# A change to a kernel

A Trainium2 kernel in raw Bass. Each change is traced through the code before it is run; then its result is given, and at the end why.

## The inputs

From the reference program:

~~~python
D_MODEL = 1024
BATCH = 1
SEQ = 128
DEPTH = 2
DEC_BATCH = 1
DEC_SEQ = 512
PAST_LEN = 128
GRID_W = 64
N_EVEN = (DEPTH + 1) // 2
N_ODD = DEPTH // 2
HA_HEADS = 4
HA_DK = 128
HA_DV = 128
HA_W = HA_HEADS * HA_DK
CHUNK = 32
MLA_HEADS = 8
MLA_DN = 64
MLA_DR = 32
MLA_DV = 64
MLA_Q_RANK = 384
MLA_KV_RANK = 256
ROPE_BASE = 10000.0
Q_BLOCK = 128
AB_IN = 5 * HA_W + MLA_Q_RANK + MLA_KV_RANK + MLA_DR
AB_OUT = HA_HEADS * HA_DV + MLA_HEADS * MLA_DV
AB_SPLITS = (HA_W, 2 * HA_W, 3 * HA_W, 4 * HA_W, 5 * HA_W, 5 * HA_W + MLA_Q_RANK, 5 * HA_W + MLA_Q_RANK + MLA_KV_RANK)
SC_W = 512
SC_K = 3
CF_W = 512
CF_K = 31
CD_IN = 3 * SC_W + 2 * CF_W
CD_OUT = SC_W + CF_W
CD_SPLITS = (SC_W, 2 * SC_W, 3 * SC_W, 3 * SC_W + CF_W)
N_GROUPS = 4
EXP_PER_GROUP = 8
N_EXPERTS = N_GROUPS * EXP_PER_GROUP
EXP_FF = 128
TOP_K = 2
ALPHA = (2.0 * DEPTH) ** 0.25
BETA = (8.0 * DEPTH) ** -0.25
LN_EPS = 1e-5
RMS_EPS = 1e-6
F32 = jnp.float32
~~~

The reference program's inputs, by name, type and shape:

~~~text
x_prompt: float32 [1, 128, 1024]
x_sample: float32 [1, 512, 1024]
state_hgrn_fwd: float32 [1, 1, 4, 128, 128]
state_hgrn_bwd: float32 [1, 1, 4, 128, 128]
cache_mla_ckv: float32 [1, 1, 128, 256]
cache_mla_krope: float32 [1, 1, 128, 32]
c: float32 [1, 1024]
c_ctx: float32 [1024]
mod_w: float32 [2, 1024, 6144]
mod_b: float32 [2, 6144]
ln_g: float32 [2, 2, 1024]
ln_b: float32 [2, 2, 1024]
ab_w_in: float32 [1, 1024, 3232]
ab_w_out: float32 [1, 1024, 1024]
hgrn_lb_logits: float32 [2, 2, 512]
hgrn_norm_g: float32 [1, 128]
mla_q_norm_g: float32 [1, 384]
mla_w_uq: float32 [1, 384, 768]
mla_kv_norm_g: float32 [1, 256]
mla_w_ukv: float32 [1, 256, 1024]
cd_w_in: float32 [1, 1024, 2560]
cd_w_out: float32 [1, 1024, 1024]
sc_conv_w: float32 [1, 3, 512]
cf_conv_w: float32 [1, 31, 512]
cf_conv_b: float32 [1, 512]
cf_ln_g: float32 [1, 512]
cf_ln_b: float32 [1, 512]
moe_w_group: float32 [2, 1024, 4]
moe_w_expert: float32 [2, 1024, 32]
moe_w_gate: float32 [2, 32, 1024, 128]
moe_w_up: float32 [2, 32, 1024, 128]
moe_w_down: float32 [2, 32, 128, 1024]
~~~

## The kernel

This version passes the check below. Parts that the changes do not touch are left out, as marked.

~~~python
import concourse.bass as bass
from concourse import mybir
from contextlib import ExitStack
import numpy as np
D = 1024
KD = D // 128
NT = 5
NLAT = 512
NTOK = 640
CH = 32
HA, DK = 4, 128
MH, DN, DR, DV = 8, 64, 32, 64
QR, KVR = 384, 256
AB_IN = 5 * 512 + QR + KVR + DR
NE, NG, EG, FF = 32, 4, 8, 128
# ... lines 16 to 24 left out
NEXTRA = 4 * (((2 * NTOK) // (SL + 1) + 3) // 4)
# ... lines 26 to 28 left out
CONST_COLS = [("ident", 128), ("sel", 2), ("pidx", 1), ("mask_f", 128), ("mask_b", 128), ("tri", 128), ("ones", 192),
              ("iota", 128), ("reset", 160), ("perm", 128), ("cos", 512), ("sin", 512),
              ("first_slot", 32), ("extra_slot", 32), ("block_part", 32),
              ("pair_id", NCOL), ("iota_h", 128), ("scan_g", 20), ("scan_t", 160), ("quads", NEXTRA // 4)]
# ... lines 33 to 38 left out
NCONST = _at
def constants():
# ... lines 41 to 46 left out
    put("ident", slice(None), np.eye(128))
# ... lines 48 to 50 left out
    put("ones", slice(None), 1.0)
# ... lines 52 to 75 left out
    put("quads", slice(None), 4 * np.arange(NEXTRA // 4)[None, :])
# ... lines 77 to 81 left out
MOD_STEP = {5 * p + t: 4 * p + i for p in range(4) for i, t in enumerate((0, 1, 2, 4)) if p or t}
# ... lines 83 to 91 left out
def fill_groups():
    names = []
    for step in FILL_AT:
        for piece in step[0] + step[1]:
            name = piece[:-1] if piece[0] in ("fb", "fbc") else piece
            if name not in names:
                names.append(name)
    return {name: n for n, name in enumerate(names)}
CD_ORDER = (3, 4, 1, 2, 0)
CD_BEHIND = {(0, 1): [("mean",)], (0, 2): [("var", 0), ("var", 1)]}
TAP_ROUNDS = (7, 4, 2)
# ... lines 103 to 110 stand in the diff
        if l == 0:
            g += [(kind, 0, c) for kind, c in FIRST_MODS]
        if l == 0:
            g.append(("xT", 0, 0))
            for t in range(NT):
                g.append(("cq", t))
                if t == 0:
                    g.append(("xT", 0, 1))
                if t + 2 < NT:
                    g.append(("xT", 0, t + 2))
                g.append(("nT", t - 1 if t else NT))
                if t:
                    g.append(("v", t - 2 if t > 1 else 4))
# ... lines 124 to 129 left out
            for n, (p, t) in enumerate(steps):
                if n + 1 < len(steps):
                    g += both("s", *steps[n + 1])
                if n in KEY_STEP:
                    g.append(("kN", KEY_STEP[n]))
                if n in QUERY_STEP:
                    g.append(("qN", QUERY_STEP[n]))
                if n in (4, 5):
                    g.append(("qR" if n == 4 else "qP", 1))
                g += both("pt", p, t)
                if n in MOD_STEP:
                    g.append(("mod",) + ATTN_MODS[MOD_STEP[n]])
                if n - 1 in MOD_STEP and mod_result(*ATTN_MODS[MOD_STEP[n - 1]]):
                    g.append(mod_result(*ATTN_MODS[MOD_STEP[n - 1]]))
            for c in range(2):
                for j in range(4):
                    g.append(("hq", c, j))
                    if (c, j) == (0, 0):
                        g.append(("o", 3, 4))
                    if (c, j) in PROJ_MODS:
                        g.append(("mod",) + PROJ_MODS[c, j])
# ... lines 151 to 155 left out
                    g += [("cd", c, j)] + CD_BEHIND.get((c, j), [])
        for kind, t in OUT_ORDER:
            if kind != "oaT":
                g.append((kind, l, t))
# ... lines 160 to 167 stand in the diff
    ACT = mybir.ActivationFunctionType
    AX = mybir.AxisListType
    GROUP = psum_groups()
    FILL = fill_groups()
    ctx = ExitStack()
    with ctx:
        def sb(name, shape, dt=f32):
            return ctx.enter_context(nc.sbuf_tensor(name, shape, dt))
        def sem(name):
            return ctx.enter_context(nc.semaphore(name))
        C = sb("consts", [128, NCONST])
# ... lines 179 to 182 left out
        GR = sb("gate_rows", [128, 2048])
# ... lines 184 to 215 left out
        RI = sb("extra_pairs", [128, 1], i32)
        IXG = sb("gather_now", [128, 2], i32)
        IXY = sb("scatter_now", [128, 2], i32)
        PS = ctx.enter_context(nc.psum_tensor("ps", [128, 4, 1024], f32))
        def const(name, rows=slice(0, 128)):
            a, b = COFF[name]
            return C[rows, a:b]
        ident = const("ident")
# ... lines 224 to 226 left out
        YD = nc.dram_tensor("expert_rows", [2 * NTOK, D], f32).ap()
        slot_full = [sem(f"slot_full{i}") for i in range(4)]
        slot_free = [sem(f"slot_free{i}") for i in range(4)]
# ... lines 230 to 246 left out
        fill_full, fill_free = sem("fill_full"), sem("fill_free")
# ... lines 248 to 254 left out
        rt_hot, d_lnb, wr_folded, rows_ready = sem("rt_hot"), sem("d_lnb"), sem("wr_folded"), sem("rows_ready")
# ... lines 256 to 265 left out
        def moe_sems(l):
            names = ["xw0", "xw1", "xwd0", "xwd1", "g0", "g1", "t", "xa", "xv", "gu", "sg", "hid", "ht", "hc",
                     "down", "ya", "yv", "s0", "s1", "s_ix", "pool_passed", "x_slot"]
# ... lines 269 to 271 left out
        pair_down = [sem(f"pair_down{i}") for i in range(4)]
        gathered = [sem(f"gathered{i}") for i in (2, 3)]
        d_r5 = sem("d_r5")
        z_ready, y_half = sem("z_ready"), sem("y_half")
# ... lines 276 to 303 stand in the diff
            return bank(b)
        def pair_bank(u):
            return bank(2 + u % 2)
        def result_bank(u, half):
            return bank(4 + 2 * (u % 2) + half)
        def at_least(eng, which, value):
            if not isinstance(value, int) or value > 0:
                eng.wait_ge(which, value)
# ... lines 312 to 392 left out
        GATE_ROW, NORM_ROWS = GR[0:1, :], GR[32:33, :]
# ... lines 394 to 417 left out
        WITEM["rows",] = {"last": ("xT", 0, NT - 1)}
        def item(name, s, last, parts):
            words_in[s] += 16 * len(parts)
            WITEM[name] = {"slot": s, "value": words_in[s], "parts": parts, "last": last, "before": in_slot[s]}
            in_slot[s] = name
            items.append(name)
# ... lines 424 to 441 left out
        for a, (l, c) in enumerate(ATTN_MODS):
# ... lines 443 to 458 left out
        for n, c in enumerate(CD_ORDER):
# ... lines 460 to 466 left out
        def weights(pe, *name):
            it = WITEM[name]
            pe.wait_ge(w_full[it["slot"]], it["value"])
            return slot3(it["slot"])
        NP0 = NE // 2
# ... lines 472 to 483 left out
        def _(sp):
            sp.dma_start(C[:, 0:NFIRST], A["consts"][:, 0:NFIRST]).then_inc(d_const, 16)
# ... lines 486 to 493 left out
            def load_parts(l):
                for i in range(2):
                    sp.wait_ge(d_mr[i], 64 * (4 * l + 4))
                at_least(sp, d_mod, MOD_DMAS * l)
# ... lines 498 to 512 left out
            def load_item(n):
# ... lines 514 to 516 left out
                for dst, src in it["parts"]:
                    sp.dma_start(dst, src).then_inc(w_full[it["slot"]], 16)
# ... lines 519 to 532 left out
            for l in range(2):
                m = MS[l]
                lo, hi = (0, N_ITEMS0) if l == 0 else (N_ITEMS0, len(items))
                for n in range(lo, hi):
# ... lines 537 to 552 left out
                    if n == 5:
                        sp.dma_start(X[:, 1:4, :], xs[:, 1:4, :]).then_inc(d_x[1], 16)
                        sp.dma_start(X[:, 4, :], A["x_prompt"][0]).then_inc(d_x[1], 16)
                        sp.dma_start(C[:, NFIRST:NCONST], A["consts"][:, NFIRST:NCONST]).then_inc(d_const_b, 16)
                    if items[n] == ("wo", 1, 0):
                        load_folds(1)
                    if n == N_ITEMS0 + 2:
                        sp.wait_ge(d_mod, MOD_DMAS * 2)
                        emptied(sp, "gate", 0, 1)
# ... lines 562 to 567 left out
                if l == 0:
# ... lines 569 to 572 left out
                    sp.wait_ge(fill_full, len(FILL))
# ... lines 574 to 579 left out
                for u in range(NP0):
# ... lines 581 to 583 left out
                    at_least(sp, m["down"], u - 3)
# ... lines 585 to 588 left out
                quads = sp.value_load(RI[0:1, 0:1], min_val=0, max_val=NEXTRA // 4)
                with sp.If(quads > 0):
                    with sp.Fori(0, quads) as j:
# ... lines 592 to 606 left out
        def _(pool):
# ... lines 608 to 649 left out
            for l in range(2):
# ... lines 651 to 683 left out
                def second_norm_rows():
                    pool.wait_ge(x_ready, 10 * l + 5)
                    filled(pool, "xT", 1, 2)
                    pool.dma_start(LNR[:, 0, :], A["ln_g"][l, 1].partition_broadcast(128)).then_inc(d_lnb, 16)
                    pool.dma_start(LNR[:, 1, :], A["ln_b"][l, 1].partition_broadcast(128)).then_inc(d_lnb, 16)
# ... lines 689 to 697 left out
                pool.dma_start(GATE_ROW, MODD[l, 3:4].rearrange("i g c -> i (g c)")).then_inc(d_r5, 16)
                if l:
                    pool.dma_start(NORM_ROWS[:, 0:1024], A["ln_g"][l, 1:2, :]).then_inc(d_lnb, 16)
                    pool.dma_start(NORM_ROWS[:, 1024:2048], A["ln_b"][l, 1:2, :]).then_inc(d_lnb, 16)
                for u in range(NP0):
# ... lines 703 to 707 left out
                    if u < NP0 - 2:
                        gather(u % 4, TIY[:, 0, u + 4:u + 5])
                    pool.wait_ge(m["ya"], u + 1)
                    pool.wait_ge(m["yv"], u + 1)
                    if u in (NP0 - 4, NP0 - 3):
                        pool.sem_inc(m["x_slot"], 1)
                    at_least(pool, m[f"s{par}"], 16 * (u // 2))
                    scatter(par, TIY[:, 1, u:u + 1])
                pool.wait_ge(rt_ready, l + 1)
                quads = pool.value_load(RI[0:1, 0:1], min_val=0, max_val=NEXTRA // 4)
                with pool.If(quads > 0):
                    with pool.Fori(0, quads) as j:
                        for u in range(2):
                            pool.wait_ge(m["t"], j * 2 + (NP0 + u + 1))
                            pool.wait_ge(m[f"g{u}"], j * 16 + 4 * NP0 + 16)
                            pool.sem_inc(m["pool_passed"], 1)
                            column(IXG[:, u:u + 1], 0, j * 2 + (NP0 + u + 2), j * 4 + (2 * u + 1))
                            gather(u, IXG[:, u:u + 1])
                            pool.wait_ge(m[f"s{u}"], j * 16 + 8 * NP0)
                            pool.sem_inc(m["pool_passed"], 1)
                            column(IXY[:, u:u + 1], 1, j * 2 + (NP0 + u), j * 4 + (2 * u + 2))
                            pool.wait_ge(m["ya"], j * 2 + (NP0 + u + 1))
                            pool.wait_ge(m["yv"], j * 2 + (NP0 + u + 1))
                            pool.sem_inc(m["x_slot"], 1)
                            scatter(u, IXY[:, u:u + 1])
                pool.wait_ge(m["s0"], quads * 16 + 8 * NP0)
                pool.wait_ge(m["s1"], quads * 16 + 8 * NP0)
                pool.wait_ge(m["g0"], quads * 16 + (4 * NP0 + 16))
                pool.wait_ge(m["g1"], quads * 16 + (4 * NP0 + 16))
                pool.sem_inc(moe_done, 1)
                if l == 0:
                    second_norm_rows()
                    pool.wait_ge(d_lnb, 32)
                    filled(pool, "xT", 1, 4)
# ... lines 742 to 747 left out
        def _(act):
# ... lines 749 to 754 left out
            def h_evac0(t):
                g = 0 if t < 4 else 1
                filled(act, "xT", 0, t)
                for k in range(4):
                    ins = A_(HT[:, k, t * 128:t * 128 + 128], ps("xT", 0, t)[:, k * 128:k * 128 + 128], ACT.Identity,
                             bias=MC[:, 0, 0, k, g:g + 1], scale=MC[:, 0, 1, k, g:g + 1])
                release(ins, "xT", 0, t)
# ... lines 762 to 779 left out
            for i, (a, b) in enumerate(((0, 1), (0, 0), (1, 0))):
# ... lines 781 to 790 left out
                    ins = A_(HT[:, k, t * 128:t * 128 + 128], ps("xT", 1, t)[:, k * 128:k * 128 + 128], ACT.Identity,
                             bias=MC[:, 1, 0, k, g:g + 1], scale=MC[:, 1, 1, k, g:g + 1])
# ... lines 793 to 898 left out
            def turned_keys(i):
# ... lines 900 to 902 left out
                A_(KTT[:, i % 2, :], bank(1)[:, 0:256], ACT.Copy).then_inc(h_turned, 1)
# ... lines 904 to 934 left out
            for i in range(20):
# ... lines 936 to 943 left out
                if d == 0:
                    t = n
                    act.wait_ge(ho_full, i + 1)
                    A_(HO[:, t, 256 * hp:256 * hp + 256], bank(2)[:, 0:256], ACT.Copy).then_inc(ho_free, 1)
# ... lines 948 to 965 left out
            for l in range(2):
                m = MS[l]
                if l == 1:
# ... lines 969 to 995 left out
                    for c in CD_ORDER:
                        f = ACT.Sigmoid if c == 4 else ACT.Copy
                        for j in range(4):
# ... lines 999 to 1011 left out
                            elif c == 2:
                                release(A_(SQ[:, j, 0:640], src[:, 0:640], f), "cd", c, j)
                            elif c == 4:
# ... lines 1015 to 1038 left out
                def turned(n0, u):
                    act.wait_ge(m["t"], n0 + (u + 1))
                    at_least(act, m["gu"], n0 + (u - 1))
                    A_(XGT[:, u % 2, 0:512], turned_bank(0), ACT.Copy).then_inc(m["xa"], 1)
                def pairs(n0, s0, count):
                    turned(n0, 0)
                    for u in range(count):
                        act.wait_ge(m["gu"], n0 + (u + 1))
                        at_least(act, m["hid"], n0 + (u - 1))
# ... lines 1048 to 1051 left out
                        at_least(act, m[f"s{u % 2}"], s0 + 16 * (u // 2))
                        A_(ZT[:, u % 2, 0:512], result_bank(u, 0), ACT.Copy).then_inc(m["ya"], 1)
                emptied(act, "tb", l)
                pairs(0, 0, NP0)
                act.wait_ge(rt_ready, l + 1)
                quads = act.value_load(RI[0:1, 0:1], min_val=0, max_val=NEXTRA // 4)
                with act.If(quads > 0):
                    with act.Fori(0, quads) as j:
                        pairs(j * 2 + NP0, j * 16 + 8 * NP0, 2)
# ... lines 1061 to 1064 left out
                broadcast("gate", R5)
                if l:
                    broadcast("norm", LNR)
# ... lines 1068 to 1082 left out
        def _(dve):
# ... lines 1084 to 1118 left out
            def h_evac0(t):
                g = 0 if t < 4 else 1
                filled(dve, "xT", 0, t)
                for k in range(4, KD):
                    ins = V.tensor_scalar(HT[:, k, t * 128:t * 128 + 128], ps("xT", 0, t)[:, k * 128:k * 128 + 128],
# ... lines 1124 to 1151 left out
            for k in range(2):
                for t in range(NT):
                    ins = V.tensor_scalar(PAY[:, k, t:t + 1], const("pidx"), 128.0 * t + k * NTOK + 1.0, None, ALU.add)
# ... lines 1155 to 1176 left out
            cosr, sinr = const("cos"), const("sin")
# ... lines 1178 to 1271 left out
            def out_add(i):
# ... lines 1273 to 1277 left out
                V.tensor_tensor(dst, bank(2)[:, 0:256], dst, ALU.add).then_inc(ho_free, 1)
# ... lines 1279 to 1303 left out
            for i in range(20):
# ... lines 1305 to 1307 left out
                mask = const("mask_f" if d == 0 else "mask_b").bitcast(i32).unsqueeze(1).to_broadcast([128, 2, 128])
# ... lines 1309 to 1311 left out
                V.copy_predicated(SC[:, d, i % 2, :, :], mask,
                                  bank(0)[:, 0:256].rearrange("p (h t) -> p h t", h=2)).then_inc(h_masked, 1)
# ... lines 1314 to 1316 left out
                for step in range(4):
                    j = step if d == 0 else 3 - step
                    for hh in range(2):
                        at = 20 * hh + t * 4 + j
                        nxt = ST[:, i % 2, hh, step, :] if step < 3 else CAR[:, i % 3, hh, :]
                        ins = V.scalar_tensor_tensor(out=nxt, in0=state_before(i, n, step, hh), scalar=HE[:, u % 2, at:at + 1],
                                                     in1=bank(4 + j)[:, hh * 128:hh * 128 + 128], op0=ALU.mult, op1=ALU.add)
                        if step == 3 and hh == 1:
                            ins.then_inc(h_state, 1)
                        elif hh == 1:
# ... lines 1327 to 1333 left out
                if u < 3:
                    if n == 0:
                        chunk_sums(u + 1)
                    elif n == 1:
                        decay_arguments(u + 1)
                    elif n == 2:
                        decayed_rows(u + 1)
                    elif n == 3:
                        carried_rows(u + 1)
                elif n >= 2:
# ... lines 1344 to 1365 left out
            def gated_convolutions():
# ... lines 1367 to 1369 left out
                def gate(j):
# ... lines 1371 to 1391 left out
                for j in range(4):
                    gate(j)
# ... lines 1394 to 1437 left out
            for l in range(2):
# ... lines 1439 to 1448 left out
                    dve.wait_ge(cd_out, 8)
                def expert_rows(t):
                    b, g = t % 2, (0 if t < 4 else 1)
                    if t >= 2:
# ... lines 1453 to 1458 stand in the diff
                    dve.wait_ge(ln_shift, 10 * l + t + 1)
                    filled(dve, "lg", l, t)
                    release(V.scalar_tensor_tensor(out=LG[:, t, :], in0=ps("lg", l, t)[:, 0:36], scalar=RSD[:, t, 1:2],
                                                   in1=LGADD[:, 0, g, :], op0=ALU.mult, op1=ALU.add), "lg", l, t)
# ... lines 1463 to 1465 left out
                def fold_router():
# ... lines 1467 to 1477 left out
                    for i, dst in enumerate((WRX, WBX)):
# ... lines 1479 to 1482 left out
                    for i, src in enumerate((WBX, WRX)):
# ... lines 1484 to 1491 left out
                def choose(t0, n):
# ... lines 1493 to 1495 left out
                    first_best(LG[:, ts, 0:4], n, 4, const("scan_g")[:, 0:4 * n], gm[:, ts], of(2, 4), of(2, 4, 20),
# ... lines 1497 to 1503 left out
                    reset32 = const("reset")[:, 0:32 * n]
# ... lines 1505 to 1507 left out
                for t in range(NT):
# ... lines 1509 to 1513 left out
                    if t < 4:
# ... lines 1515 to 1528 left out
                        expert_rows(t)
                        if t == 0:
                            fold_router()
                    else:
# ... lines 1533 to 1543 left out
                            dve.wait_ge(z_ready, 6 * l + t + half + 1)
                            chain(V.bn_stats(ST6[:, b, half, :], ZT[:, b, w]))
                            if half == 0:
                                logits(2)
                                choose(0, 3)
# ... lines 1549 to 1554 stand in the diff
                def by_tile(a):
                    return a.rearrange("p (t e) -> p t e", t=NT)
                def by_expert(a):
                    return a.rearrange("p (e t) -> p t e", t=NT)
                chain(V.tensor_tensor(by_expert(TAKEN), by_tile(RT[:, 3, :]), by_tile(RT[:, 4, :]), ALU.add))
                V.tensor_tensor_scan(UPTO, const("scan_t"), TAKEN, 0.0, ALU.mult, ALU.add).then_inc(rt_mask, 1)
                H4 = HOT.rearrange("p i s -> p (i s)")[:, 0:320].rearrange("p (k t e) -> p k t e", k=2, t=NT)
                M4 = RT[:, 3:5, :].rearrange("p k (t e) -> p k t e", t=NT)
                H3 = H4.rearrange("p k t e -> p (k t) e")
# ... lines 1564 to 1570 stand in the diff
                chain(V.tensor_reduce(BASE, H3, AX.X, ALU.add))
                filled(dve, "ct", l)
                rank, total = ps("ct", l)[:, 0:160], ps("ct", l)[:, 512:544]
                chain(V.tensor_scalar(NXM[:, 0:32], total, 1.0 / SL, MAGIC, ALU.mult, ALU.add))
                chain(V.tensor_scalar(NXB[:, 1:33], NXM[:, 0:32], -MAGIC, 0.0, ALU.add, ALU.max))
                chain(V.tensor_tensor_scan(XE[:, 0:32], const("ones")[:, 0:32], NXB[:, 0:32], 0.0, ALU.mult, ALU.add))
                chain(V.scalar_tensor_tensor(out=XB[:, 0:32], in0=XE[:, 0:32], scalar=float(SL), in1=const("extra_slot"), op0=ALU.mult, op1=ALU.add))
# ... lines 1578 to 1589 left out
                chain(V.tensor_tensor(PAIR, SLOTM.unsqueeze(2).to_broadcast([128, 2 * NT, NCOL]),
                                      const("pair_id").unsqueeze(1).to_broadcast([128, 2 * NT, NCOL]), ALU.is_equal))
                PAY10 = PAY[:, :, :].rearrange("p k t -> p (k t)")
                for i in range(2 * NT):
                    V.tensor_scalar(HOT[:, i, :], const("iota_h"), INPAIR[:, i:i + 1], PAY10[:, i:i + 1], ALU.is_equal,
# ... lines 1595 to 1605 left out
                def extra_blocks():
                    chain(V.tensor_tensor(XI[:, 0:32], XE[:, 0:32], NXB[:, 1:33], ALU.add))
                    chain(V.tensor_tensor(RS[:, 8, 0:NEXTRA // 4], XI[:, 31:32].to_broadcast([128, NEXTRA // 4]), const("quads"), ALU.is_gt))
                    chain(V.tensor_reduce(RS[:, 7, 0:1], RS[:, 8, 0:NEXTRA // 4], AX.X, ALU.add))
                    chain(V.tensor_copy(RI[:, :], RS[:, 7, 0:1]))
                    chain(V.tensor_tensor(EXW, XI[:, 0:32].unsqueeze(1).to_broadcast([128, NEXTRA, NE]),
                                          const("iota")[:, 0:NEXTRA].unsqueeze(2).to_broadcast([128, NEXTRA, NE]), ALU.is_le))
                    chain(V.tensor_reduce(EXF, EXW, AX.X, ALU.add))
                    V.tensor_scalar(EXI[:, :], EXF, float(NE - 1), None, ALU.min).then_inc(rt_ready, 1)
                def weights_of_pairs():
# ... lines 1616 to 1621 left out
                    for k in range(2):
                        for t in range(NT):
                            V.tensor_scalar(pair_diagonal(k * NT + t), ident, W12[:, k, t:t + 1], None, ALU.mult).then_inc(pair_diag, 1)
                def turned(n0, u):
                    dve.wait_ge(m["t"], n0 + (u + 1))
                    at_least(dve, m["gu"], n0 + (u - 1))
                    V.tensor_copy(XGT[:, u % 2, 512:1024], turned_bank(1)).then_inc(m["xv"], 1)
                def pairs(n0, s0, count):
                    turned(n0, 0)
                    for u in range(count):
                        dve.wait_ge(m["sg"], n0 + (u + 1))
                        at_least(dve, m["ht"], n0 + (u - 1))
                        V.tensor_tensor(HID[:, u % 2, :], pair_bank(u)[:, 128:256], SG[:, u % 2, :], ALU.mult).then_inc(m["hid"], 1)
                        dve.wait_ge(m["ht"], n0 + (u + 1))
                        at_least(dve, m["down"], n0 + (u - 1))
# ... lines 1637 to 1640 left out
                        at_least(dve, m[f"s{u % 2}"], s0 + 16 * (u // 2))
                        V.tensor_copy(ZT[:, u % 2, 512:1024], result_bank(u, 1)).then_inc(m["yv"], 1)
                        if count == NP0 and u == 2:
                            extra_blocks()
                        if count == NP0 and u == 4:
                            weights_of_pairs()
                pairs(0, 0, NP0)
                dve.wait_ge(rt_ready, l + 1)
                quads = dve.value_load(RI[0:1, 0:1], min_val=0, max_val=NEXTRA // 4)
                with dve.If(quads > 0):
                    with dve.Fori(0, quads) as j:
                        pairs(j * 2 + NP0, j * 16 + 8 * NP0, 2)
# ... lines 1653 to 1663 left out
                emptied(dve, "gate", l, 1)
                def mixed_rows(t, done):
                    q, g = 10 * l + 5 + t, (0 if t < 4 else 1)
                    b = q % 2
                    filled(dve, "ys", l, t)
                    release(V.tensor_tensor(ZT[:, b, :], ps("ys", l, t), R5[:, g, :], ALU.mult), "ys", l, t)
                    emptied(dve, "ys", l, t)
                    return V.scalar_tensor_tensor(out=ZT[:, b, :], in0=X[:, t, :], scalar=ALPHA, in1=ZT[:, b, :],
                                                  op0=ALU.mult, op1=ALU.add, accum_out=done)
                def final_rows(t):
# ... lines 1674 to 1676 left out
                    emptied(dve, "norm", 1, 1)
# ... lines 1678 to 1682 left out
                if l == 0:
# ... lines 1684 to 1691 left out
                    filled(dve, "xT", 1, 4)
                    for k in range(4, KD):
                        ins = V.tensor_scalar(HT[:, k, 512:640], ps("xT", 1, 4)[:, k * 128:k * 128 + 128],
# ... lines 1695 to 1705 left out
        def _(pe):
            T = nc.tensor
            def mod_product(l, c):
                weights(pe, "mod", l, c)
                open_group(pe, "mod", l, c)
                w = slot3(WITEM[("mod", l, c)]["slot"])[:, 0:4096].rearrange("p (k n) -> p k n", k=8)
# ... lines 1712 to 1716 left out
            def mod_turn(l, c):
                emptied(pe, "mod", l, c)
                open_group(pe, "modb", l, c)
                for b in range(4):
                    ins = T.matmul(ps("modb", l, c)[:, 2 * b:2 * b + 2], MR[:, c % 2, b * 128:b * 128 + 128],
                                   const("sel"), start=True, stop=True)
# ... lines 1723 to 1725 left out
            def x_turn0(t):
                pe.wait_ge(d_x[0 if t == 0 else 1], 16 if t == 0 else 32)
                at_least(pe, h_half, t if t > 1 else 0)
                open_group(pe, "xT", 0, t)
                for k in range(KD):
                    ins = T.transpose(ps("xT", 0, t)[:, k * 128:k * 128 + 128], X[:, t, k * 128:k * 128 + 128], ident)
                close_group(ins, "xT", 0, t)
            def turn_normed(t):
                if t < NT:
                    pe.wait_ge(norm_ready, t + 1)
                    at_least(pe, cq_turned, t)
# ... lines 1737 to 1741 left out
                if t < NT:
                    for r in range(3):
                        T.transpose(ps("nT", t)[:, r * 128:r * 128 + 128], src[:, r * 128:r * 128 + 128], ident)
                rows = CQ[:, t, QR:672] if t < NT else CC
                for r in range(2):
                    T.transpose(ps("nT", t)[:, 512 + r * 128:640 + r * 128], rows[:, r * 128:r * 128 + 128], ident)
                for j in range(4):
                    ins = T.matmul(ps("nT", t)[32 * j:32 * j + 32, 768:896], rows[:, KVR:288], ident, start=True, stop=True)
                close_group(ins, "nT", t)
            def mixed_sum(l, t):
                pe.wait_ge(d_y[t], 32 * (l + 1))
                open_group(pe, "ys", l, t)
                for k in range(2):
                    for b in range(2):
                        c = slice(512 * b, 512 * b + 512)
                        ins = T.matmul(ps("ys", l, t)[:, c], pair_diagonal(k * NT + t), YB[k][:, t, c],
                                       start=(k == 0), stop=(k == 1))
                close_group(ins, "ys", l, t)
            def x_turn1(t):
                pe.wait_ge(ln_normed, NT + t + 1)
                open_group(pe, "xT", 1, t)
                for k in range(KD):
                    ins = T.transpose(ps("xT", 1, t)[:, k * 128:k * 128 + 128], X[:, t, k * 128:k * 128 + 128], ident)
                close_group(ins, "xT", 1, t)
            def broadcast_row(kind, l, h, ones, row):
                open_group(pe, kind, l, h)
                for b in range(2):
                    at = 1024 * h + 512 * b
                    ins = T.matmul(ps(kind, l, h)[:, 512 * b:512 * b + 512], ones, row[:, at:at + 512], start=True, stop=True)
                close_group(ins, kind, l, h)
# ... lines 1772 to 1785 stand in the diff
                open_group(pe, *name)
                for a, b in ((0, 512), (512, 640)):
                    if b == 640 and name[0] == "cd":
                        emptied(pe, "xT", 1, 4)
# ... lines 1790 to 1819 left out
            T.matmul(v[:, 192:288], V1[:, :], C[0:96, 0:96], start=True, stop=True)
            T.matmul(v[:, 16:60], V2[:, :], C[0:44, 0:44], start=True, stop=True)
            close_group(T.matmul(v[:, 64:188], V3[:, :], C[0:124, 0:124], start=True, stop=True), "vec")
# ... lines 1823 to 1826 left out
            wa, wb = w8(weights(pe, "cqa")), w8(slot3(WITEM[("cqb",)]["slot"]), AB_IN - 3072)
            uq = slot3(WITEM[("uq",)]["slot"])[:, 0:2304].rearrange("p (k n) -> p k n", k=3)
            ukv = slot3(WITEM[("ukv",)]["slot"])[:, 1280:3328].rearrange("p (k n) -> p k n", k=2)
# ... lines 1830 to 1842 left out
            for t in range(NT):
                emptied(pe, "xT", 0, t)
# ... lines 1845 to 1854 left out
            perm = const("perm")
# ... lines 1856 to 1872 left out
            def query_columns(name, heads, columns):
                n = 128 // len(heads)
                open_group(pe, *name)
                for a, b in ((0, 512), (512, 640)):
                    for r in range(3):
                        for i, h in enumerate(heads):
# ... lines 1879 to 1911 left out
            def weighted_values(n, out):
# ... lines 1913 to 1916 left out
                for j, kb in enumerate(blocks):
# ... lines 1918 to 1922 left out
            def turn_weights(n):
                p, t = divmod(n, NT)
                for i in range(2):
# ... lines 1926 to 1931 left out
                    for j in range(len(key_blocks(t))):
                        ins = T.transpose(ps("pt", h, t)[:, j * 128:j * 128 + 128], PB[n % 2][i][:, j * 128:j * 128 + 128], ident)
# ... lines 1934 to 1976 left out
            def scores_keys(i):
# ... lines 1978 to 1984 left out
                at_least(pe, h_masked, i)
                for hh in range(2):
                    ins = T.matmul(bank(0)[:, hh * 128:hh * 128 + 128], k[:, hh, tc], q[:, hh, tc], start=True, stop=True)
                ins.then_inc(hs_full, 1)
                at_least(pe, h_turned, i)
                for hh in range(2):
                    ins = T.transpose(bank(1)[:, hh * 128:hh * 128 + 128], k[:, hh, tc], ident)
                ins.then_inc(hk_full, 1)
            def chunk_products(i):
# ... lines 1994 to 1997 left out
                at_least(pe, h_state, i)
                for hh in range(2):
                    h = 2 * hp + hh
                    for j in range(4):
                        r = slice(32 * j, 32 * j + 32)
                        ins = T.matmul(bank(4 + j)[:, hh * 128:hh * 128 + 128], KTT[r, i % 2, hh * 128:hh * 128 + 128],
                                       HV[r, t, h * 128:h * 128 + 128], start=True, stop=True)
                ins.then_inc(hd_full, 1)
            def mixed_outputs(i):
# ... lines 2007 to 2013 left out
                at_least(pe, ho_free, i)
                o, q = bank(2), by_head(q_tilde(u))
# ... lines 2016 to 2025 left out
            def filler(piece):
                kind = piece[0]
                if kind == "fb":
# ... lines 2029 to 2032 left out
                    for k in range(4 * part, 4 * part + 4):
                        ins = T.matmul(bank(3), w[:, k, j * 128:j * 128 + 128], HT[:, k, 0:512], start=(k == 0), stop=(k == KD - 1))
                    if part:
                        close_group(ins, "fb", j)
                elif kind == "fbc":
# ... lines 2038 to 2041 left out
                    for j in (2 * part, 2 * part + 1):
                        for k in range(KD):
                            ins = T.matmul(bank(3)[:, j * 128:j * 128 + 128], w[:, k, j * 128:j * 128 + 128], HT[:, k, 512:640],
# ... lines 2045 to 2047 left out
                else:
# ... lines 2049 to 2051 left out
                    for k in range(KD):
                        ins = T.matmul(bank(3)[:, 0:256], HT[:, k, t * 128:t * 128 + 128], w[:, k, 256 * half:256 * half + 256],
# ... lines 2054 to 2071 left out
            pe.wait_ge(fill_free, len(FILL))
            def gated_turn(t):
                pe.wait_ge(o_ready, 4 - t if t < 4 else 5)
                open_group(pe, "oaT", t)
                for j in range(4):
                    ins = T.transpose(ps("oaT", t)[:, j * 128:j * 128 + 128], HO[:, t, j * 128:j * 128 + 128], ident)
# ... lines 2078 to 2080 left out
            for l in range(2):
                m = MS[l]
                if l == 1:
                    for t in range(4):
                        emptied(pe, "xT", 1, t)
                    def column_sums(name, src, b):
                        return [T.matmul(ps(*name)[:, (b * 512 if name[0] == "mean" else 0):(b * 512 if name[0] == "mean" else 0) + 328],
                                         const("ones")[:, 0:128], src[:, j, b * 328:b * 328 + 328], start=(j == 0), stop=(j == 3))
# ... lines 2089 to 2104 left out
                def turn_rows(t):
                    open_group(pe, "hT", l, t)
                    for k in range(KD):
                        if k == 0 or (k == 4 and t == 4):
                            pe.wait_ge(z_ready, 6 * l + t + 1 + k // 4)
                        ins = T.transpose(ps("hT", l, t)[:, k * 128:k * 128 + 128], ZT[:, t % 2, k * 128:k * 128 + 128], ident)
# ... lines 2111 to 2122 left out
                for kind, t in OUT_ORDER:
                    if (kind, t) in IN_LAST_TILE:
                        continue
# ... lines 2126 to 2128 left out
                    elif kind == "y":
                        if l == 0:
                            emptied(pe, "oaT", t)
                        if l == 1 and t == 0:
                            first_out(w0, w1)
                            continue
# ... lines 2135 to 2137 left out
                    elif kind == "ab":
                        pe.wait_ge(d_mod, MOD_DMAS * 2 + 64 * (l + 1))
                        open_group(pe, "ab", l, t)
                        close_group(T.matmul(ps("ab", l, t)[:, 0:32], MR[0:32, 0, 0:128], C[0:32, 0:32], start=True, stop=True),
                                    "ab", l, t)
                    elif kind == "bias":
                        pe.wait_ge(wr_folded, 6 * (l + 1))
                        open_group(pe, "bias", l, t)
                        ins = T.matmul(ps("bias", l, t)[:, 0:144], const("ones")[:, 0:128], FOLDED.rearrange("p i g n -> p (i g n)"),
                                       start=True, stop=True)
                        close_group(ins, "bias", l, t)
                    elif kind == "hT":
# ... lines 2150 to 2152 left out
                def keep_clock(i, count):
                    name = ("clock", l, i)
                    open_group(pe, *name)
                    for k in range(count):
                        ins = T.matmul(ps(*name)[:, 0:512], ident, C[:, 0:512], start=True, stop=True)
                        if k == count - 2:
                            close_group(ins, *name)
                    release(ins, *name)
                keep_clock(0, 3)
                open_group(pe, "ct", l)
                T.matmul(ps("ct", l)[:, 512:544], const("ones")[:, 0:128], const("block_part"), start=True, stop=False)
                pe.wait_ge(rt_mask, l + 1)
                T.matmul(ps("ct", l)[:, 512:544], const("ones")[:, 0:128], RT[:, 5, :].rearrange("p (e t) -> p e t", t=NT)[:, :, NT - 1],
# ... lines 2166 to 2179 stand in the diff
                for t in range(1, NT):
                    emptied(pe, "lg", l, t)
                emptied(pe, "ct", l)
                emptied(pe, "tb", l)
                def turn(n0, u, b, landed, value):
                    pe.wait_ge(landed, value)
                    at_least(pe, m["xa"], n0 + u)
                    at_least(pe, m["xv"], n0 + u)
                    rows = XG[b].rearrange("s (p k) -> s k p", k=KD)
                    for k in range(KD):
                        ins = T.transpose(turned_bank(k // 4)[:, (k % 4) * 128:(k % 4) * 128 + 128], rows[:, k, :], ident)
                    ins.then_inc(m["t"], 1)
                def gate_up(n0, u, at_pair):
                    pe.wait_ge(m["xa"], n0 + (u + 1))
                    pe.wait_ge(m["xv"], n0 + (u + 1))
                    at_least(pe, m["hc"], n0 + (u - 1))
# ... lines 2196 to 2202 left out
                def turn_hidden(n0, u):
                    pe.wait_ge(m["hid"], n0 + (u + 1))
                    T.transpose(pair_bank(u)[:, 256:384], HID[:, u % 2, :], ident).then_inc(m["ht"], 1)
                def down(n0, u, at_pair):
                    pe.wait_ge(m["hc"], n0 + (u + 1))
                    at_least(pe, m["ya"], n0 + (u - 1))
                    at_least(pe, m["yv"], n0 + (u - 1))
# ... lines 2210 to 2221 left out
                for u in range(NP0):
# ... lines 2223 to 2225 left out
                    if u + 1 < NP0:
# ... lines 2227 to 2231 left out
                quads = pe.value_load(RI[0:1, 0:1], min_val=0, max_val=NEXTRA // 4)
                with pe.If(quads > 0):
                    with pe.Fori(0, quads) as j:
                        n0 = j * 2 + NP0
                        def slot_of_extra(u):
                            return u
                        def extra_turn(u):
                            turn(n0, u, u, m[f"g{u}"], j * 16 + (4 * NP0 + 16))
                        extra_turn(0)
                        for u in range(2):
                            pe.wait_ge(m[f"xw{u}"], j * 64 + 64)
                            gate_up(n0, u, slot_of_extra)
                            if u == 0:
                                extra_turn(1)
# ... lines 2246 to 2251 stand in the diff
_INS = ['x_prompt', 'x_sample', 'state_hgrn_fwd', 'state_hgrn_bwd', 'cache_mla_ckv', 'cache_mla_krope', 'c', 'c_ctx',
        'mod_w', 'mod_b', 'ln_g', 'ln_b', 'ab_w_in', 'ab_w_out', 'hgrn_lb_logits', 'hgrn_norm_g', 'mla_q_norm_g',
        'mla_w_uq', 'mla_kv_norm_g', 'mla_w_ukv', 'cd_w_in', 'cd_w_out', 'sc_conv_w', 'cf_conv_w', 'cf_conv_b',
        'cf_ln_g', 'cf_ln_b', 'moe_w_group', 'moe_w_expert', 'moe_w_gate', 'moe_w_up', 'moe_w_down']
# ... lines 2256 to 2272 left out
~~~

## The check

Each version is built for the chip and then run in the instruction-level simulator with its race detector on. The run must end, and the outputs must be finite and agree with the reference within bounds. A version can fail by a data race, a semaphore race, a deadlock, NaN or inf, wrong values, a read of memory that it has not written, or a refusal by the build. The simulator fills memory that was never written with NaN and refuses most reads of bytes that still belong to an earlier tile.

## Change 1, to the kernel above

~~~diff
--- before.py
+++ after.py
@@ -103,8 +103,8 @@
 OUT_ORDER = [("y", 0), ("oaT", 4), ("ab", 0), ("y", 1), ("hT", 0), ("y", 2), ("bias", 0), ("hT", 1), ("lg", 0), ("y", 3), ("hT", 2), ("lg", 1),
              ("y", 4), ("hT", 3), ("lg", 2), ("lg", 3), ("hT", 4), ("lg", 4)]
 IN_LAST_TILE = [("hT", 3), ("lg", 2)]
-COMBINE_ORDER = [[("gate", 0), ("gate", 1), ("ys", 0), ("ys", 1), ("ys", 2), ("xT", 0), ("ys", 3), ("xT", 1), ("ys", 4), ("xT", 2), ("xT", 3), ("xT", 4)],
-                 [("gate", 0), ("gate", 1), ("ys", 0), ("norm", 0), ("norm", 1)] + [("ys", t) for t in range(1, NT)]]
+COMBINE_ORDER = [[("slot", 0), ("gate", 0), ("gate", 1), ("ys", 0), ("ys", 1), ("ys", 2), ("xT", 0), ("ys", 3), ("xT", 1), ("ys", 4), ("xT", 2), ("xT", 3), ("xT", 4)],
+                 [("slot", 0), ("gate", 0), ("gate", 1), ("norm", 0), ("norm", 1)] + [("ys", t) for t in range(NT)]]
 def psum_groups():
     g = [("vec",)]
     for l in range(2):
@@ -160,8 +160,17 @@
             elif l == 0:
                 g.append((kind, t))
         g += [("clock", l, 0), ("ct", l), ("clock", l, 1), ("tb", l), ("clock", l, 2)]
-        g += [(kind, 1 if kind == "xT" else l, t) for kind, t in COMBINE_ORDER[l]]
-    return {name: n for n, name in enumerate(g)}
+        for kind, t in COMBINE_ORDER[l]:
+            g.append((kind, t) if kind == "slot" else (kind, 1 if kind == "xT" else l, t))
+    where, used, slot = {}, [0] * 4, 0
+    for name in g:
+        if name[0] == "slot":
+            slot = name[1]
+            continue
+        where[name] = (slot, used[slot])
+        used[slot] += 1
+        slot = (slot + 1) % 4
+    return where
 def build(nc, A, O):
     f32, i32, bf16 = mybir.dt.float32, mybir.dt.int32, mybir.dt.bfloat16
     ALU = mybir.AluOpType
@@ -276,28 +285,27 @@
         def ps(*name):
             if name in FILL:
                 return bank(3)
-            return PS[:, GROUP[name] % 4, :]
+            return PS[:, GROUP[name][0], :]
         def open_group(pe, *name):
             if name in FILL:
                 at_least(pe, fill_free, FILL[name])
                 return
-            n = GROUP[name]
-            if n >= 4:
-                pe.wait_ge(slot_free[n % 4], n // 4)
+            slot, uses = GROUP[name]
+            at_least(pe, slot_free[slot], uses)
         def close_group(ins, *name):
-            ins.then_inc(fill_full if name in FILL else slot_full[GROUP[name] % 4], 1)
+            ins.then_inc(fill_full if name in FILL else slot_full[GROUP[name][0]], 1)
         def filled(eng, *name):
             if name in FILL:
                 eng.wait_ge(fill_full, FILL[name] + 1)
             else:
-                eng.wait_ge(slot_full[GROUP[name] % 4], GROUP[name] // 4 + 1)
+                eng.wait_ge(slot_full[GROUP[name][0]], GROUP[name][1] + 1)
         def release(ins, *name):
-            ins.then_inc(fill_free if name in FILL else slot_free[GROUP[name] % 4], 1)
+            ins.then_inc(fill_free if name in FILL else slot_free[GROUP[name][0]], 1)
         def emptied(eng, *name):
             if name in FILL:
                 eng.wait_ge(fill_free, FILL[name] + 1)
             else:
-                eng.wait_ge(slot_free[GROUP[name] % 4], GROUP[name] // 4 + 1)
+                eng.wait_ge(slot_free[GROUP[name][0]], GROUP[name][1] + 1)
         def bank(b):
             return PS[:, b // 2, (b % 2) * 512:(b % 2) * 512 + 512]
         def turned_bank(b):
@@ -1453,6 +1461,10 @@
                         dve.wait_ge(d_hst[b], 16 * ((3 if b == 0 else 2) * l + (t - 2) // 2 + 1))
                     dve.wait_ge(ln_normed, 10 * l + t + 1)
                     chain(V.tensor_tensor(HB[:, b, :], X[:, t, :], R4[:, g, :], ALU.mult))
+                    if t < 4:
+                        shifted_rows(t)
+                def shifted_rows(t):
+                    b, g = t % 2, (0 if t < 4 else 1)
                     V.tensor_tensor(HB[:, b, :], HB[:, b, :], R3[:, g, :], ALU.add).then_inc(h_ready, 1)
                 def logits(t):
                     g = 0 if t < 4 else 1
@@ -1549,6 +1561,7 @@
                         V.bn_aggr(MV[:, b, :], ST6[:, b, :, :]).then_inc(ln_var, 1)
                         scale_shift(q)
                 logits(3)
+                expert_rows(4)
                 logits(4)
                 choose(3, 2)
                 TAKEN, UPTO = RT[:, 0, :], RT[:, 5, :]
@@ -1564,7 +1577,7 @@
                 D4 = GROUP_GAP.rearrange("p (t g) -> p t g", t=NT)
                 V.tensor_tensor(D4, gl, gm.unsqueeze(2).to_broadcast([128, NT, 4]), ALU.subtract).then_inc(rt_exp_in, 1)
                 V.tensor_tensor(ex, m2, m1, ALU.subtract).then_inc(rt_exp_in, 1)
-                expert_rows(4)
+                shifted_rows(4)
                 V.memset(NXB[:, 0:1], 0.0)
                 chain(V.tensor_tensor(H4.rearrange("p k t e -> p (k t) e"), M4.rearrange("p k t e -> p (k t) e"),
                                       const("first_slot").unsqueeze(1).to_broadcast([128, 2 * NT, NE]), ALU.mult))
@@ -1772,14 +1785,10 @@
             def combine(l):
                 pe.wait_ge(pair_diag, 2 * NT * (l + 1))
                 for kind, t in COMBINE_ORDER[l]:
+                    if kind == "slot" or kind in ("gate", "norm"):
+                        continue
                     if kind == "ys":
                         mixed_sum(l, t)
-                    elif kind == "gate":
-                        pe.wait_ge(d_r5, 16 * (l + 1))
-                        broadcast_row(kind, l, t, const("ones")[0:1, 0:128], GATE_ROW)
-                    elif kind == "norm":
-                        pe.wait_ge(d_lnb, 64)
-                        broadcast_row(kind, l, t, const("ones")[32:33, 0:128], NORM_ROWS)
                     else:
                         x_turn1(t)
             def project_cm(name, w, col):
@@ -2166,14 +2175,14 @@
                          start=False, stop=True)
                 T.matmul(ps("ct", l)[:, 0:160], const("ones")[:, 0:128], RT[:, 5, :], start=True, stop=False)
                 close_group(T.matmul(ps("ct", l)[:, 0:160], const("tri"), RT[:, 0, :], start=False, stop=True), "ct", l)
-                keep_clock(1, 4)
+                keep_clock(1, 8)
                 open_group(pe, "tb", l)
                 for i in range(2 * NT):
                     pe.wait_ge(rt_hot, 2 * NT * l + i + 1)
                     ins = T.matmul(ps("tb", l)[:, 0:NCOL], HOT[:, i, :], PAIR[:, i, :],
                                    start=(i == 0), stop=(i == 2 * NT - 1))
                 close_group(ins, "tb", l)
-                keep_clock(2, 5)
+                keep_clock(2, 7)
                 emptied(pe, "hT", l, 4)
                 for i in range(3):
                     emptied(pe, "clock", l, i)
@@ -2246,6 +2255,18 @@
                             turn_hidden(n0, u)
                             pe.wait_ge(m[f"xwd{u}"], j * 32 + 32)
                             down(n0, u, slot_of_extra)
+                pe.wait_ge(d_r5, 16 * (l + 1))
+                for h in range(2):
+                    broadcast_row("gate", l, h, const("ones")[0:1, 0:128], GATE_ROW)
+                pe.wait_ge(m["ya"], quads * 2 + NP0)
+                pe.wait_ge(m["yv"], quads * 2 + NP0)
+                if l:
+                    pe.wait_ge(d_lnb, 64)
+                    for h in range(2):
+                        broadcast_row("norm", l, h, const("ones")[32:33, 0:128], NORM_ROWS)
+                else:
+                    for k in range(5):
+                        T.matmul(bank(6), ident, C[:, 0:512], start=True, stop=True)
                 pe.wait_ge(moe_done, l + 1)
                 combine(l)
     return nc
~~~

### Trace

1. Hunks in order.
- `COMBINE_ORDER` gains `("slot", 0)` in both layers, and in layer 1 `norm` moves before `ys 0`.
- `psum_groups` returns `(slot, uses)` per name instead of a running number.
- `ps`, `open_group`, `close_group`, `filled`, `release` and `emptied` use that pair with `slot_full` and `slot_free`.
- `expert_rows` is split. Its add becomes `shifted_rows`, called inside for t < 4. For tile 4 the multiply moves before `logits(4)`, and the add takes the old place.
- `combine` skips `slot`, `gate` and `norm`.
- `keep_clock(1, 4)` becomes 8 and `keep_clock(2, 5)` becomes 7.
- After the expert loop, PE now issues the gate rows (PSUM slots 0, 1). It then waits for `ya` and `yv`. Layer 1 next issues the norm rows (slots 2, 3), and layer 0 issues five filler matmuls into bank 6. `moe_done` and `combine` follow.

2. Slot numbering before the first jump. The loop starts with `slot = 0` and steps `(slot + 1) % 4`. Name n therefore gets `(n % 4, n // 4)`, exactly the old slot and count. `open_group` uses `at_least`, so uses 0 emits no wait, matching the old `if n >= 4`.

3. Layer 0 combine by hand.
- gate0 s0, gate1 s1, ys0 s2, ys1 s3, ys2 s0, xT0 s1, ys3 s2, xT1 s3, ys4 s0, xT2 s1, xT3 s2, xT4 s3.
- Layer 1 then begins at s0.
- In layer 1: gate0 s0, gate1 s1, norm0 s2, norm1 s3, ys0 s0, ys1 s1, ys2 s2, ys3 s3, ys4 s0.

Does PE open in that order? Printed PE code issues `for h in range(2): broadcast_row("gate"...)`, then norm, then `combine` with the remaining ys and xT in list order. It does.

4. Can one slot's counter be met by the wrong increments? Each name adds one to `used[slot]`. Each open waits until `slot_free[slot]` equals all earlier uses of that slot. So two groups of one slot are never outstanding together, whatever the jump skips. The third group in a slot waits for 2, the tenth for 9. The clock groups release themselves on PE after their own open. Increments stay in sequence on every slot.

5. Are all slots empty at expert entry? The last four groups are ct, clock1, tb and clock2, on four different slots. PE waits `emptied` for each before the expert turns, so the jump to slot 0 lands on a drained slot.

6. Gate 0 goes to slot 0, banks 0 and 1, used for the expert turns through `turned_bank`. The ps slot and the turn indices fit banks 0 and 1. Who still reads them? ACT reads `turned_bank(0)` before `xa`, and DVE reads `turned_bank(1)` before `xv`. The last `gate_up` on PE waited for both at n0 + u + 1. With 16 pairs and quads = 0 that is 16; with quads = 1 it is 18. No turn follows. The PE stream orders the gate matmuls after those waits.

7. Gate 1 goes to slot 1, banks 2 and 3 (`bank(2 + u % 2)`). Readers are the read on ACT before `sg`, the `HID` product on DVE before `hid`, and the copy behind `hc`. The last `down` waits `m["hc"] >= n0 + u + 1`. `hc` follows `ht`, which follows `hid`, which follows `sg`. All reads of both banks have ended, so the PSUM collision rule in the Trainium skill's PSUM page (two engines on one bank and quadrant) is kept.

8. Norm rows go to banks 4 to 7, and the filler to bank 6. `result_bank(u, half)` is 4 + 2(u%2) + half, read by ACT before `ya` and DVE before `yv`. PE waits `quads * 2 + NP0` for each: 16 at quads 0, 20 at quads 2. These are the full totals, since `pairs` adds one per trip. So both result pairs have been read. Bank 6 lies in slot 3, whose next group is ys1 on PE itself with `start=(k == 0)`. MATMULs complete in program order (TensorE page), and the DVE read waits for ys1's close. Filler values are overwritten. Operands are `ident` and `C[:, 0:512]`, as in `keep_clock`, with a 512-column fp32 output: one bank.

9. Is `quads` valid after the branch? It is loaded before `pe.If`. Pool uses `quads * 16 + ...` after its own branch in the same manner, and the load is unconditional.

10. Could this deadlock? `d_r5` comes from Pool's `dma_start(GATE_ROW...)`, issued before its pair loop. `d_lnb` reaches 32 in layer 0's `second_norm_rows` and 64 with the two layer-1 rows, also before the pair loop. Neither needs the new matmuls. ACT reaches `broadcast("gate", R5)` after `pairs`, then norm: the PE order. The waits directly before Pool's `moe_done` are on scatters and gathers. In layer 1, ys0 needs gate0's release, which ACT gives whether or not lines 1061 to 1064 first wait for `moe_done`. No cycle shows.

11. Does ACT now write R5 or LNR too early? The gate copy may now precede `moe_done`. Layer 0's R5 readers are `mixed_rows` on DVE, before layer 1's router. The layer-0 LNR readers on Pool raise `x_ready`, for which Pool waits before it loads LNR for layer 1. Whether R5 or LNR overlays a buffer that scatters or gathers still use stands in left-out lines. The same holds for `emptied(sp, "gate", 0, 1)`, which formerly implied `moe_done` and no longer does. What SP loads behind it, lines 562 to 567, is left out.

12. Layer 1's `GATE_ROW` overwrite: Pool writes it after layer 0's combine. The gate read by PE precedes layer 0's xT turns, and Pool has waited `filled(pool, "xT", 1, 4)`. That read is finished.

13. The `expert_rows` split. For t = 0 to 3 the instructions are identical. For t = 4: b = 0, g = 1, wait `d_hst[0]` at 16·(3l + 2), that is 32 then 80, covering the stores of tiles 0 and 2. Next comes `ln_normed >= 10l + 5`, then the chained multiply. Can the earlier waits block? The tile-2 store follows `h_ready` for t = 2, issued before. `ln_normed` for tile 4 follows `scale_shift(q)`, issued just above `logits(3)`. The producer's queue order is left out; a cycle would need it to want `logits(4)` first, and nothing printed says so.

14. Between multiply and add, are the halves safe? `shifted_rows(4)` reads HB[:, 0], written under `chain`, and intervening DVE operations name LG, RT, GROUP_GAP and others. Overlays of HB are unprinted. `h_ready` is raised only by the add, so the store cannot take the half-made tile. The closure name exists before the first call at t = 0.

15. `keep_clock(1, 8)` closes at k = 6 and releases at k = 7; `(2, 7)` closes at 5 and releases at 6. The group still has one close and one release. The counters are unchanged.

16. Weighing. No printed line yields a fault. The riskiest new access is the gate matmul into banks 2 and 3 before `moe_done`, closed by `pe.wait_ge(m["hc"], n0 + (u + 1))` in `down`. Bank 6 and the norm banks are closed by the `ya`/`yv` totals. The remaining doubt is a data race through the weakened SP guard or an overlay of R5, LNR or HB, then a deadlock from the earlier `ln_normed` wait. The forecast is a pass.

Verdict before the run: it passes the check (chance of passing: 77 in 100).

### Result

The version passed the check. It also gave the right result on a Trainium2 chip.

## Why change 1 passed

A near version failed with a data race:

~~~text
PsumBankConflict: PSUM bank conflict (core 0): Activation READ(ps) and the earlier PE WRITE(ps) both use PSUM bank 0, partitions 0-31, and nothing orders them: the earlier instruction is PE instruction #2519 and engine Activation is only synchronized with PE instructions through #2511.
Prior Instruction I-8669 :  PE Matmult out=[dt.float32@ps_set:[[4096, 128], [1, 512]]] in=[dt.float32@consts_set:[[2584, 128], [1, 512]], dt.float32@consts_set:[[2584, 128], [1, 128]]] start_tensor_calc=True stop_tensor_calc=True tile_size=(128, 128) tile_position=(0, 0) 
[cut]
~~~

From that version to this one:

~~~diff
--- before.py
+++ after.py
@@ -2259,12 +2259,13 @@
                 for h in range(2):
                     broadcast_row("gate", l, h, const("ones")[0:1, 0:128], GATE_ROW)
+                pe.wait_ge(m["ya"], quads * 2 + NP0)
+                pe.wait_ge(m["yv"], quads * 2 + NP0)
                 if l:
                     pe.wait_ge(d_lnb, 64)
-                    pe.wait_ge(m["ya"], quads * 2 + NP0)
-                    pe.wait_ge(m["yv"], quads * 2 + NP0)
                     for h in range(2):
                         broadcast_row("norm", l, h, const("ones")[32:33, 0:128], NORM_ROWS)
-                for k in range(3 if l else 7):
-                    T.matmul(bank(0) if k % 2 else bank(1), ident, C[:, 0:512], start=True, stop=True)
+                else:
+                    for k in range(5):
+                        T.matmul(bank(6), ident, C[:, 0:512], start=True, stop=True)
                 pe.wait_ge(moe_done, l + 1)
                 combine(l)
~~~

The easiest place to break was the tail after the expert loop, where PE writes PSUM that ACT or DVE may still be reading.

`GROUP` puts `gate 0` in slot 0, which is banks 0 and 1. ACT's `broadcast("gate", R5)` comes after the pairs. In the near version the filler after the gate rows wrote `bank(0) if k % 2 else bank(1)`, with no `open_group` and no wait for ACT's release of `gate 0`. The message fits: a PE matmul into bank 0 with `consts` operands, #2519, while ACT is synchronized with PE only through #2511. The read is likely ACT's copy of `gate 0`; the message does not name the line.

The passing version writes `bank(6)`, in layer 0 only. Bank 6 is `result_bank(u, 0)` for odd u, and ACT reads it before `ya`. The waits for `quads * 2 + NP0` now stand ahead of both branches and cover that read. Bank 6 lies in slot 3. Its next group in layer 0 is `ys 1`, written by PE in program order with `start=(k == 0)`, and DVE reads it only after its close. In layer 1 the norm rows take slots 2 and 3 behind the same waits.

The deciding rule is the Trainium skill's PSUM page: two engines on one bank and quadrant must be ordered. The message enforces it too.

The trace in hindsight. The forecast was right. Step 8 decided it: bank 6 is free once `ya` and `yv` reach 16 plus 2 per quad, and PE alone writes it before `ys 1`.

Step 10 is false in "Neither needs the new matmuls". `second_norm_rows` waits `filled(pool, "xT", 1, 2)`, and PE issues layer 0's gate rows before that group. So `d_lnb` does depend on layer 0's new matmuls. Layer 1's increment of `d_r5` does too, because Pool waits `filled(pool, "xT", 1, 4)` before it reaches layer 1. Both are harmless: the wait for 64 on `d_lnb` and the wait for 32 on `d_r5` stand only in layer 1, after PE has issued layer 0's gate rows.

Steps 6, 7, 11, 13 and 14 rest partly on left-out lines. The pass shows that the doubts about the SP guard, overlays of R5, LNR or HB, and the earlier `ln_normed` wait caused no failure in this run.

To carry over. When filler matmuls are added outside the slot protocol, find which group owns the target bank and which engine still reads it; a closed group is not free until its reader has released it.
